# A change to a kernel

A Trainium2 kernel in raw Bass. Each change is traced through the code before it is run; then its result is given, and at the end why.

## The inputs

From the reference program:

~~~python
D_MODEL = 1024
BATCH = 1
SEQ = 256
DEPTH = 1
CHUNK = 64
N_META = 16
Q_BLOCK = 128
ROPE_THETA = 10000.0
NORM_EPS = 1e-6
NEG_INF = -1e30
FOX_HEADS = 8
FOX_HEAD_DIM = 64
DSA_HEADS = 8
Q_RANK = 256
KV_RANK = 128
QK_NOPE_DIM = 64
QK_ROPE_DIM = 32
V_HEAD_DIM = 64
IDX_HEADS = 4
IDX_HEAD_DIM = 64
IDX_ROPE_DIM = 32
IDX_TOPK_MAX = 256
N_EXPERTS = 32
TOP_K = 4
D_EXPERT = D_MODEL
SWIGLU_ALPHA = 1.702
SWIGLU_LIMIT = 7.0
EXPERT_BLOCK = 128
FOX_WIDTH = FOX_HEADS * FOX_HEAD_DIM
DSA_WIDTH = DSA_HEADS * V_HEAD_DIM
IN_SPLITS = (FOX_WIDTH, FOX_WIDTH, FOX_WIDTH, FOX_HEADS, Q_RANK, KV_RANK, QK_ROPE_DIM, IDX_HEAD_DIM, IDX_HEADS, D_MODEL, D_MODEL)
D_IN = sum(IN_SPLITS)
kernel_name = 'hybrid_fox_dsa_moe_meta_layer'
_drawn_inputs = setup_inputs
def setup_inputs(seed: int = 0) -> dict:
    key = jax.random.key(seed)
    ks = jax.random.split(key, 24)
    f32 = jnp.float32
    L = DEPTH
    def nrm(k, shape, scale):
        return jax.random.normal(k, shape, f32) * scale
    def gain(k, shape):
        return 1.0 + 0.02 * jax.random.normal(k, shape, f32)
    return {
        'x': nrm(ks[0], (BATCH, SEQ, D_MODEL), 1.0),
        'meta_tokens': nrm(ks[1], (N_META, D_MODEL), 1.0),
        'norm_mix_g': gain(ks[2], (L, D_MODEL)),
        'w_in': nrm(ks[3], (L, D_MODEL, D_IN), D_MODEL ** -0.5),
        'b_forget': nrm(ks[4], (L, FOX_HEADS), 0.1),
        'q_norm_g': gain(ks[5], (L, Q_RANK)),
        'w_uq': nrm(ks[6], (L, Q_RANK, DSA_HEADS * (QK_NOPE_DIM + QK_ROPE_DIM)), Q_RANK ** -0.5),
        'kv_norm_g': gain(ks[7], (L, KV_RANK)),
        'w_uk': nrm(ks[8], (L, DSA_HEADS, QK_NOPE_DIM, KV_RANK), KV_RANK ** -0.5),
        'w_uv': nrm(ks[9], (L, DSA_HEADS, KV_RANK, V_HEAD_DIM), KV_RANK ** -0.5),
        'w_qidx': nrm(ks[10], (L, Q_RANK, IDX_HEADS * IDX_HEAD_DIM), Q_RANK ** -0.5),
        'kidx_ln_g': gain(ks[11], (L, IDX_HEAD_DIM)),
        'kidx_ln_b': nrm(ks[12], (L, IDX_HEAD_DIM), 0.02),
        'w_branch_a': nrm(ks[13], (L, FOX_WIDTH, D_MODEL), FOX_WIDTH ** -0.5),
        'w_branch_b': nrm(ks[14], (L, DSA_WIDTH, D_MODEL), DSA_WIDTH ** -0.5),
        'w_out': nrm(ks[15], (L, D_MODEL, D_MODEL), D_MODEL ** -0.5),
        'norm_ffn_g': gain(ks[16], (L, D_MODEL)),
        'w_router': nrm(ks[17], (L, D_MODEL, N_EXPERTS), D_MODEL ** -0.5),
        'b_router': nrm(ks[18], (L, N_EXPERTS), 0.01),
        'w_gate_up': nrm(ks[19], (L, N_EXPERTS, D_MODEL, 2 * D_EXPERT), D_MODEL ** -0.5),
        'b_gate_up': nrm(ks[20], (L, N_EXPERTS, 2 * D_EXPERT), 0.01),
        'w_down': nrm(ks[21], (L, N_EXPERTS, D_EXPERT, D_MODEL), D_EXPERT ** -0.5),
        'b_down': nrm(ks[22], (L, N_EXPERTS, D_MODEL), 0.01),
        'norm_final_g': gain(ks[23], (D_MODEL,)),
    }
def setup_inputs(seed=0):
    import zlib
    import numpy as np
    out = dict(_drawn_inputs(seed))
    spreads = {}
    factors = {'kv_norm_g': 3.241, 'b_gate_up': 8.0, 'b_down': 8.0, 'norm_final_g': 2.904}
    for name, (base, spread) in spreads.items():
        noise = np.random.default_rng([zlib.crc32(name.encode()), seed]).standard_normal(out[name].shape)
        drawn = base * np.exp(spread * noise) if base else spread * noise
        out[name] = jnp.asarray(drawn.astype(out[name].dtype))
    for name, factor in factors.items():
        out[name] = (out[name] * factor).astype(out[name].dtype)
    return out
~~~

## The kernel

This version passes the check below. Parts that the changes do not touch are left out, as marked.

~~~python
import concourse.bass as bass
from concourse import mybir
from contextlib import ExitStack
P = 128
D = 1024
SEQ = 256
META = 16
KEYS = META + SEQ
CH = D // P
HEADS = 8
HD = 64
NOPE, ROPE = 64, 32
QK = NOPE + ROPE
QRANK, KVRANK = 256, 128
IH, ID = 4, 64
TOPK_SEL = 64
EXPERTS, TOPK = 32, 4
ARENA = 31800
CAP = 64
PAIRS = EXPERTS // 2
RCOLS = EXPERTS + 2
EPS = 1e-6
NEG = -1e30
RANK0 = 1000.0
TAKEN = -3e38
C_QA, C_KA, C_VA, C_MID = 0, 512, 1024, 1536
MID = 8 + QRANK + KVRANK + ROPE + ID + IH
C_GA = C_MID + MID
C_GB = C_GA + D
D_IN = C_GB + D
M_F, M_CQ, M_CKV, M_KR, M_KI, M_IW = 0, 8, 264, 392, 424, 488
TILES = [(P, META), (P, META + P), (META, 0)]
WIDTH = [META + P, META + 2 * P]
K_ID, K_LT, K_ONE, K_FM, K_CM, K_IOTA, K_COS, K_SIN = 0, 128, 256, 384, 656, 928, 992, 1040
K_THR = 1088
KCOLS = 1092
SLOT = 2048
NSLOT = 8
MIX_LOADS = 24
GU_ROWS = 4
DN_ROWS = 2 * GU_ROWS
EWIDTH = GU_ROWS * 2 * D
ESLOT = 2 * NSLOT * SLOT // EWIDTH
GU_LOADS = CH // GU_ROWS
EXPERT_LOADS = GU_LOADS + 1
PASS_LOADS = EXPERTS * EXPERT_LOADS
PASS_USES = PASS_LOADS // ESLOT
QUARTERS = 4
QWIDTH = EWIDTH // QUARTERS
UNROLL = 2
TURN_LOADS = 2 * UNROLL * EXPERT_LOADS
TURN_USES = TURN_LOADS // ESLOT
TURNS = PAIRS // UNROLL
KEPT = D // 2 // P
REFILL_END = 3 * ESLOT
LOAD_TURNS = (PASS_LOADS - ESLOT - REFILL_END) // TURN_LOADS
BIAS_TURN = 3
LAST_READ = [("mid", 2)] * 2 + [("ka", 1), ("ka", 3), ("qa", 1), ("qa", 3)] + [("va", 2)] * 2 \
    + [("gate", 2 * m + 1) for m in range(8)] + [("ba", 3)] * 2 + [("bb", 3)] * 2 \
    + [None] * 2 + [("out", 1, 1)] * 2
V_MIX, V_FFN, V_Q, V_KV, V_ROWS = 0, 8, 16, 18, 19
LATENT = 32
# ... lines 63 to 91 left out
def attention_items():
    return [(b, t, 2 * pair + u) for b in range(2) for pair in range(HEADS // 2) for u in range(2) for t in range(2)]
WARM_UP = 3
ROT = 6
def build(nc, x, meta, w_in, b_forget, w_uq, w_uk, w_uv, w_qidx, kln_g, kln_b, w_a, w_b, w_out,
# ... lines 97 to 99 left out
    ALU, ACT, AX = mybir.AluOpType, mybir.ActivationFunctionType, mybir.AxisListType
    JOBS = mixer_jobs()
    JOB = {name: n for n, name in enumerate(JOBS)}
    ITEMS = attention_items()
    ctx = ExitStack()
    with ctx:
        def sb(name, cols, dt=f32):
            return ctx.enter_context(nc.sbuf_tensor(name, [P, cols], dt))
        def sem(name):
            return ctx.enter_context(nc.semaphore(name))
# ... lines 110 to 114 left out
        biasT = sb("biasT", 16 * EXPERTS)
# ... lines 116 to 127 left out
        arena = sb("arena", ARENA)
        at = [0]
        def take(n):
            at[0] += n
            assert at[0] <= ARENA, at[0]
            return arena[:, at[0] - n:at[0]]
# ... lines 134 to 147 left out
        logf = take(4 * 24)
        freed = at[0]
        gaS = take(CH * SEQ)
        gbS = take(CH * SEQ)
        oaT = take(4 * SEQ).rearrange("p (c k) -> p c k", c=4)
        obT = take(4 * SEQ).rearrange("p (c k) -> p c k", c=4)
        at[0] = tail = max(at[0], 15 * D)
        xnT = take(CH * KEYS).rearrange("p (c k) -> p c k", c=CH)
        qcat = take(HEADS * SEQ)
# ... lines 157 to 165 left out
        ukT = take(512)
        assert at[0] - tail >= NSLOT * SLOT
        more = arena[:, tail:tail + NSLOT * SLOT]
        rel = oaT.rearrange("p c k -> p (c k)")[:, 0:3 * KEYS]
        wq = gaS.rearrange("p (c n) -> p c n", c=2)
# ... lines 171 to 183 left out
        pT = [half[:, n * 640:(n + 1) * 640] for half in (pT, late) for n in range(2)]
        logf = logf.rearrange("p (a n) -> p a n", a=4)
        at[0] = 0
        hs = take(2 * D).rearrange("p (t n) -> p t n", t=2)
        gl = take(2 * D)
        hT = gl.rearrange("p (c k) -> p c k", c=CH)
        fin = gl.rearrange("p (t n) -> p t n", t=2)
        gl = gl[:, 0:D]
        xg = take(CH * P).rearrange("p (c j) -> p c j", c=CH)
        braw = arena[0:EXPERTS, at[0]:at[0] + 2 * D]
        spare = arena[:, at[0]:at[0] + D]
        glu, lin, sg, act = [take(512) for _ in range(4)]
        gfin = take(D)
        pick = take(2 * P).rearrange("p (t j) -> p t j", t=2)
        pickg = take(4 * P).rearrange("p (e t j) -> p e t j", e=2, t=2)
        gz = take(2 * EXPERTS).rearrange("p (t e) -> p t e", t=2)
        assert at[0] <= freed
        at[0] = freed
        bdn = take(D)[0:EXPERTS, :]
        yr = take(512)
        pickgT = take(2 * P)
        gT = take(2 * P)[0:EXPERTS, :]
        kept = take(KEPT * D)
        assert at[0] <= tail
        ident = kst[:, K_ID:K_ID + P]
        ltri = kst[:, K_LT:K_LT + P]
        ones = kst[:, K_ONE:K_ONE + P]
        fmask = kst[:, K_FM:K_FM + KEYS]
# ... lines 212 to 216 left out
        psum = ctx.enter_context(nc.psum_tensor("psum", [P, 8 * 512], f32))
        bank = [psum[:, n * 512:(n + 1) * 512] for n in range(8)]
        def banks(a, b):
            return psum[:, a * 512:b * 512]
        s_x = [sem(f"x_tile{t}_loaded") for t in range(3)]
        s_vec = sem("feature_vectors_loaded")
        s_vec2 = sem("latent_vectors_loaded")
        s_idn = sem("identity_loaded")
        s_kst = sem("constants_loaded")
        s_bias = sem("biases_loaded")
        s_mixw = sem("small_mixer_weights_loaded")
        s_btf = sem("biases_transposed")
        s_bT = sem("biases_in_sbuf")
        s_late = sem("late_vectors_loaded")
        s_wr = sem("router_loaded")
# ... lines 232 to 238 left out
        end_loaded = [[sem(f"quarter{q}_of_slot{n}_loaded_for_last_expert") for q in range(QUARTERS - 1)]
                      for n in range(ESLOT)]
        filled = [sem(f"bank{n}_filled") for n in range(ROT)]
        emptied = [sem(f"bank{n}_emptied") for n in range(ROT)]
        s_clear = sem("pool_cleared")
        s_ss = sem("x_squares_summed")
# ... lines 245 to 312 left out
        def job_bank(name):
            return bank[JOB[name] % ROT]
        def fill_begin(pe, name):
            n = JOB[name]
            if n >= ROT:
                pe.wait_ge(emptied[n % ROT], n // ROT)
        def fill_end(last, name):
            last.then_inc(filled[JOB[name] % ROT], 1)
        def wait_filled(eng, name):
            eng.wait_ge(filled[JOB[name] % ROT], JOB[name] // ROT + 1)
        def empty_end(last, name):
            last.then_inc(emptied[JOB[name] % ROT], 1)
        def wait_emptied(eng, name):
            eng.wait_ge(emptied[JOB[name] % ROT], JOB[name] // ROT + 1)
        def slot_done(eng, tb, o):
            idx = GU_LOADS + o
            eng.wait_ge(wide_used[idx % ESLOT], tb * (QUARTERS * TURN_USES) + QUARTERS * (idx // ESLOT + 1))
        def cols(first, n):
            return slice(first, first + n) if isinstance(first, int) else bass.ds(first, n)
        def strided(row, c, j):
            return row.rearrange("q (b p j) -> q b j p", p=P, j=j)[:, c // j, c % j, :]
        def slot(n):
            return ring[:, (n % NSLOT) * SLOT:(n % NSLOT + 1) * SLOT]
        def eslot(k):
            home, n = divmod(k % ESLOT, ESLOT // 2)
            return (ring if home else more)[:, n * EWIDTH:(n + 1) * EWIDTH]
        w_in_v = w_in[0].rearrange("(c p) n -> p c n", p=P)
        def load(sp, n, dst, src):
            if n >= NSLOT:
                wait_filled(sp, LAST_READ[n - NSLOT])
            sp.dma_start(dst, src).then_inc(slot_loaded[n % NSLOT], 16)
        def in_cols(sp, n, col, width):
            load(sp, n, slot(n)[:, 0:CH * width].rearrange("p (c n) -> p c n", c=CH),
                 w_in_v[:, :, col:col + width])
        def in_rows(sp, n, w, row):
            load(sp, n, slot(n).rearrange("p (k n) -> p k n", k=2),
                 w[0, row:row + 2 * P, :].rearrange("(k p) n -> p k n", p=P))
        def vector_rows(eng, dram, row, rows, loaded):
            eng.dma_start(vraw[row:row + rows, :], dram.rearrange("a (c p) -> (a c) p", p=P)).then_inc(loaded, 16)
        @block.sync
        def _(sp):
# ... lines 354 to 373 left out
            for k in range(4):
                in_rows(sp, 20 + k, w_out, 256 * k)
            def gate_up_rows(e, part):
                r = part * GU_ROWS * P
                return w_gu[0, cols(e, 1), r:r + GU_ROWS * P, :].rearrange("e (p j) n -> p (e j n)", j=GU_ROWS)
            def down_rows(e):
                return w_dn[0, cols(e, 1), :, :].rearrange("e (p j) n -> p (e j n)", j=DN_ROWS)
            def rows_of(idx_less, e0):
                m, part = divmod(idx_less, EXPERT_LOADS)
                return gate_up_rows(e0 + m, part) if part < GU_LOADS else down_rows(e0 + m - 1)
            def quarter_of(idx, rows, q, arrived):
                part = slice(q * QWIDTH, (q + 1) * QWIDTH)
                sp.dma_start(eslot(idx)[:, part], rows[:, part]).then_inc(arrived, 16)
            def slot_free(idx, base):
                sp.wait_ge(wide_used[idx % ESLOT], base + QUARTERS * (idx // ESLOT))
            def first_refill(base):
                for idx in range(ESLOT, REFILL_END):
                    for q in range(QUARTERS):
                        sp.wait_ge(wide_used[idx % ESLOT], base + QUARTERS * (idx // ESLOT - 1) + q + 1)
                        quarter_of(idx, rows_of(idx - GU_LOADS, 1), q,
                                   wide_loaded[idx % ESLOT] if q == QUARTERS - 1 else part_loaded[idx % ESLOT])
            def whole_load(idx, base, e0):
                slot_free(idx, base)
                sp.dma_start(eslot(idx), rows_of(idx - GU_LOADS, e0)).then_inc(wide_loaded[idx % ESLOT], 16)
            def last_loads(base):
                for idx in range(PASS_LOADS - ESLOT, PASS_LOADS):
                    if idx == PASS_LOADS - ESLOT:
                        whole_load(idx, base, 1)
                        continue
                    slot_free(idx, base)
                    rows = rows_of(idx - GU_LOADS, 1) if idx < PASS_LOADS - 1 else down_rows(EXPERTS - 1)
                    parts = QUARTERS if idx < PASS_LOADS - 1 else QUARTERS // 2
                    for q in range(parts):
                        quarter_of(idx, rows, q, wide_loaded[idx % ESLOT] if q == parts - 1 else end_loaded[idx % ESLOT][q])
# ... lines 408 to 421 left out
            def mixer_slots_free(first, last):
                for n in range(first, last):
                    job = LAST_READ[MIX_LOADS - NSLOT + n]
                    if job is None:
                        sp.wait_ge(s_half, 1)
                    else:
                        wait_filled(sp, job)
            def last_slot_ahead():
                half = EWIDTH // 2
                rows = gate_up_rows(1, 1)
                sp.dma_start(eslot(3)[:, 0:half], rows[:, 0:half]).then_inc(s_ahead, 16)
                return lambda: sp.dma_start(eslot(3)[:, half:EWIDTH], rows[:, half:EWIDTH]).then_inc(wide_loaded[3], 16)
            sp.wait_ge(s_pv, len(ITEMS) // 4)
            for idx in range(2):
# ... lines 436 to 438 left out
            sp.wait_ge(s_mg, 4)
            sp.dma_start(kept, down_rows(EXPERTS - 1)[:, EWIDTH // 2:EWIDTH]).then_inc(s_kept, 16)
            mixer_slots_free(4, 6)
            second_half = last_slot_ahead()
# ... lines 443 to 487 left out
        def _(sc):
# ... lines 489 to 499 left out
            def copy_out(name, dst, src):
                wait_filled(sc, name)
                empty_end(sc.activation(dst, src, ACT.Copy), name)
            def strips_out(name, dst, width):
                wait_filled(sc, name)
                for j in range(4):
                    ins = sc.activation(dst[0:META, 2, j * width:(j + 1) * width],
                                        job_bank(name)[32 * j:32 * j + META, 0:width], ACT.Copy)
                empty_end(ins, name)
# ... lines 509 to 531 left out
            def two_heads_out(name, dst, k, width):
                wait_filled(sc, name)
                sc.activation(dst[0:64, 2 * k, :], job_bank(name)[0:64, 0:width], ACT.Copy)
                empty_end(sc.activation(dst[0:64, 2 * k + 1, :], job_bank(name)[64:128, 0:width], ACT.Copy), name)
# ... lines 536 to 567 left out
            def output_tile(n):
                sc.wait_ge(s_pv, 2 * n + 2)
                dst = (oaT if n < 2 else obT)[:, 2 * (n % 2):2 * (n % 2) + 2, :]
                sc.activation(dst, bank[6 + n % 2].rearrange("p (c k) -> p c k", c=2), ACT.Copy).then_inc(s_on, 1)
            for i, (b, t, h) in enumerate(ITEMS):
                w = WIDTH[t]
# ... lines 574 to 578 left out
                              accum_out=rk[:, i:i + 1]).then_inc(s_exp, 1)
                if i % 2 == 1:
                    name = ("gate", i // 2)
                    dst = (gaS if i < 16 else gbS)[:, i // 2 % CH, :]
                    wait_filled(sc, name)
                    empty_end(sc.activation(dst, job_bank(name)[:, 0:SEQ], ACT.Sigmoid), name)
                if i % 8 == 3 and i > 8:
                    output_tile(i // 8 - 1)
            output_tile(3)
            sc.dma_start(braw, b_gu[0]).then_inc(s_bias, 16)
            sc.activation(st[:, 60:61], st[:, 61:62], ACT.Sqrt)
            for t in range(2):
                for n in range(2):
                    wait_emptied(sc, ("out", t, n))
                sc.activation(gfin, h1[:, t * D:(t + 1) * D], ACT.Square,
                              accum_out=st[:, 20 + t:21 + t]).then_inc(s_hss, 1)
                sc.wait_ge(s_hms, t + 1)
                sc.activation(st[:, 22 + t:23 + t], st[:, 22 + t:23 + t], ACT.Sqrt).then_inc(s_hsd, 1)
                sc.wait_ge(s_hri, t + 1)
                sc.activation(hs[:, t, :].rearrange("q (b j p) -> q b j p", p=P, j=GU_ROWS),
                              h1[:, t * D:(t + 1) * D].rearrange("q (b p j) -> q b j p", p=P, j=GU_ROWS),
                              ACT.Copy, scale=st[:, 22 + t:23 + t]).then_inc(s_hs, 1)
            sc.dma_start(bdn, b_dn[0]).then_inc(s_bdn, 16)
            sc.dma_start(gfin, norm_final_g.rearrange("(a n) -> a n", a=1).broadcast_to([P, D])).then_inc(s_gfin, 16)
            for t in range(2):
                sc.wait_ge(s_rmx, t + 1)
                sc.activation(rk[:, 64 + 32 * t:96 + 32 * t], rk[:, 32 * t:32 * t + 32], ACT.Exp,
                              bias=st[:, 24 + t:25 + t]).then_inc(s_rex, 1)
            sc.wait_ge(s_btf, 1)
            sc.activation(biasT[:], job_bank(("out", 1, 0)), ACT.Copy).then_inc(s_bT, 1)
            sc.wait_ge(s_np, 1)
            n_pass = sc.value_load(npi[0:1, 0:1], min_val=1, max_val=SEQ // CAP)
            def rows_out(tb, o, home):
                slot_done(sc, tb, o)
                sc.activation(gl.rearrange("q (b j p) -> q b j p", p=P, j=DN_ROWS),
                              banks(home, home + 2).rearrange("q (b p j) -> q b j p", p=P, j=DN_ROWS),
                              ACT.Copy).then_inc(s_gl, 1)
            def sigmoid(x):
                sc.wait_ge(s_glu, x + 1)
                sc.activation(sg, glu, ACT.Sigmoid, scale=1.702).then_inc(s_sig, 1)
            def pick_out(x, home):
                sc.wait_ge(s_pgf, x + 1)
                sc.activation(pickgT, bank[home][:, 0:2 * P], ACT.Copy).then_inc(s_pgt, 1)
            def down_out(tb, o):
                slot_done(sc, tb, o)
                sc.activation(yr, bank[1], ACT.Copy).then_inc(s_y, 1)
            def expert_pair(tb, u, last):
                a = tb * (2 * UNROLL) + 2 * u
# ... lines 627 to 631 left out
                    sigmoid(a + 1)
                down_out(tb, o + 2)
                if not last:
                    sigmoid(a + 1)
                    rows_out(tb, o + 4, 2)
                pick_out(a + 1, 0 if last else 7)
                down_out(tb, o + 3 if last else o + 5)
            with sc.Fori(0, n_pass) as b:
                rows_out(sc.snap(b * TURNS), -1, 6)
                with sc.Fori(0, BIAS_TURN) as j:
                    tb = sc.snap(b * TURNS + j)
                    for u in range(UNROLL):
                        expert_pair(tb, u, False)
                sc.wait_ge(s_gzf, b + 1)
                sc.activation(gT, bank[1][0:EXPERTS, 0:2 * P], ACT.Copy).then_inc(s_gT, 1)
                with sc.Fori(BIAS_TURN, TURNS - 1) as j:
                    tb = sc.snap(b * TURNS + j)
                    for u in range(UNROLL):
                        expert_pair(tb, u, False)
# ... lines 651 to 654 left out
            for t in range(2):
                sc.wait_ge(s_acc[t], n_pass * EXPERTS)
                sc.activation(spare, h1[:, t * D:(t + 1) * D], ACT.Square,
                              accum_out=st[:, 28 + t:29 + t]).then_inc(s_fss, 1)
# ... lines 659 to 663 left out
            for n in range(2):
                col = slice(n * 512, (n + 1) * 512)
                sc.activation(fin[:, 1, col], fin[:, 1, col], ACT.Copy, scale=st[:, 31:32]).then_inc(s_fin1, 1)
                sc.wait_ge(s_fin1, n + 1)
                sc.dma_start(out[0, P:2 * P, col], fin[:, 1, col]).then_inc(s_out, 16)
        @block.vector
        def _(dve):
            v = nc.vector
            chain = [0]
            def link(ins):
                chain[0] += 1
                ins.then_inc(s_dch, 1)
                dve.wait_ge(s_dch, chain[0])
            def scaled(dst, src, vec, cols):
                return v.tensor_tensor(dst, src, vec.unsqueeze(2).broadcast_to([P] + cols), ALU.mult)
            def rope4(dst1, dst2, x1, x2, c, s, tmp):
                a, b_, c_, d_ = tmp
                v.tensor_tensor(a, x1, c, ALU.mult)
                v.tensor_tensor(b_, x2, s, ALU.mult)
                v.tensor_tensor(c_, x1, s, ALU.mult)
                link(v.tensor_tensor(d_, x2, c, ALU.mult))
                v.tensor_tensor(dst1, a, b_, ALU.subtract)
                return v.tensor_tensor(dst2, c_, d_, ALU.add)
            def input_scale(t):
                rows = TILES[t][0]
                dve.wait_ge(s_ss, t + 1)
                v.tensor_scalar(st[:, 3 + t:4 + t], st[:, t:t + 1], 1.0 / D, EPS, ALU.mult, ALU.add).then_inc(s_ms, 1)
                dve.wait_ge(s_sd, t + 1)
                link(v.reciprocal(st[:, 3 + t:4 + t], st[:, 3 + t:4 + t]))
                src = h1[:, t * D:(t + 1) * D] if t < 2 else xs[0:META, 2 * D:3 * D]
                v.tensor_scalar(xs[0:rows, t * D:(t + 1) * D], src, st[0:rows, 3 + t:4 + t], None,
                                ALU.mult).then_inc(s_xs, 1)
            def input_features(t):
                rows, col = TILES[t]
                for n in range(2 if t < 2 else 1):
                    name = ("xT", t, n)
                    wait_filled(dve, name)
                    cs = 4 if t < 2 else CH
                    src = job_bank(name)[:, 0:cs * rows].rearrange("p (c k) -> p c k", c=cs)
                    empty_end(scaled(xnT[:, 4 * n:4 * n + cs, col:col + rows], src,
                                     vT[:, V_MIX + 4 * n:V_MIX + 4 * n + cs], [cs, rows]), name)
# ... lines 705 to 855 left out
            def pick_tile(t, col):
                return v.tensor_tensor(pick[:, t, :].rearrange("p (e j) -> p e j", e=2),
                                       iota.unsqueeze(1).broadcast_to([P, 2, CAP]),
                                       rk3[:, t, col].unsqueeze(2).broadcast_to([P, 2, CAP]), ALU.is_equal)
            def pick_pair(col):
                pick_tile(0, col)
                return pick_tile(1, col)
            def gathered(n):
                for k in range(2):
                    dve.wait_ge(s_gath, n * 2 + (k + 1))
                    scaled(xg[:, 4 * k:4 * k + 4, :], bank[k].rearrange("p (c j) -> p c j", c=4),
                           vT[:, V_FFN + 4 * k:V_FFN + 4 * k + 4], [4, P]).then_inc(s_xg, 1)
# ... lines 868 to 871 left out
            def add_projected(t, n):
                name = ("out", t, n)
                wait_filled(dve, name)
                dst = h1[:, t * D + 512 * n:t * D + 512 * (n + 1)]
                empty_end(v.tensor_tensor(dst, dst, job_bank(name), ALU.add), name)
            def features_out(t, n):
                name = ("hT", t, n)
                wait_filled(dve, name)
                src = job_bank(name).rearrange("p (c k) -> p c k", c=4)
                empty_end(scaled(hT[:, 4 * n:4 * n + 4, t * P:(t + 1) * P], src,
                                 vT[:, V_FFN + 4 * n:V_FFN + 4 * n + 4], [4, P]), name)
            def row_scale(t):
                dve.wait_ge(s_hss, t + 1)
                v.tensor_scalar(st[:, 22 + t:23 + t], st[:, 20 + t:21 + t], 1.0 / D, EPS, ALU.mult,
                                ALU.add).then_inc(s_hms, 1)
                dve.wait_ge(s_hsd, t + 1)
                v.reciprocal(st[:, 22 + t:23 + t], st[:, 22 + t:23 + t]).then_inc(s_hri, 1)
                dve.wait_ge(s_hri, t + 1)
            def choose(t):
                dve.wait_ge(s_rt, t + 1)
                link(v.scalar_tensor_tensor(lg[:, t, :], bank[7 - t][:, 0:EXPERTS], st[:, 22 + t:23 + t],
                                            brt[:], ALU.mult, ALU.add))
                m8 = top8[:, 8 * t:8 * t + 8]
                link(v.max(m8, lg[:, t, :]))
                v.tensor_scalar(st[:, 24 + t:25 + t], m8[:, 0:1], -1.0, None, ALU.mult).then_inc(s_rmx, 1)
                link(v.memset(m8[:, 4:8], 3e38))
                link(v.match_replace(wk[:, 32 * t:32 * t + 32], m8, lg[:, t, :], TAKEN))
                v.tensor_scalar(msk[:, 32 * t:32 * t + 32], wk[:, 32 * t:32 * t + 32], TAKEN / 2, None,
                                ALU.is_lt).then_inc(s_mask, 1)
                dve.wait_ge(s_mask, t + 1)
            def rank_tile(t):
                dve.wait_ge(s_rank, t + 1)
                v.scalar_tensor_tensor(rk3[:, t, 0:EXPERTS], bank[7][:, 64 + 32 * t:96 + 32 * t], RANK0,
                                       msk[:, 32 * t:32 * t + 32], ALU.add, ALU.mult).then_inc(s_rkt, 1)
                dve.wait_ge(s_rkt, t + 1)
                pick_tile(t, slice(0, 2)).then_inc(s_pick0, 1)
            add_projected(0, 0)
            add_projected(0, 1)
# ... lines 910 to 919 left out
            choose(1)
            rank_tile(1)
            link(v.tensor_reduce(st[:, 48:49], bank[7][:, 128:160], AX.X, ALU.max))
            link(v.tensor_tensor(st[:, 52:56], thr, st[:, 48:49].broadcast_to([P, SEQ // CAP]), ALU.is_lt))
            link(v.tensor_reduce(st[:, 49:50], st[:, 52:56], AX.X, ALU.add))
            v.tensor_copy(npi[:], st[:, 49:50]).then_inc(s_np, 1)
            link(v.tensor_scalar(rk3[:, :, EXPERTS:RCOLS], rk3[:, :, 0:2], -float(CAP), None, ALU.add))
            dve.wait_ge(s_np, 1)
            n_pass = dve.value_load(npi[0:1, 0:1], min_val=1, max_val=SEQ // CAP)
            dve.wait_ge(s_bT, 1)
            bias = biasT[:].rearrange("p (m e) -> p m e", e=EXPERTS)
            STEPS, GATE_STEPS = 3, 4
            TURN_STEPS = 2 * UNROLL * STEPS
            PASS_STEPS = GATE_STEPS + EXPERTS * STEPS + 1
            def gate_weights(mlink):
                dve.wait_ge(s_rex, 2)
                mlink(v.tensor_tensor(ex, ex, msk, ALU.mult))
                mlink(v.tensor_reduce(st[:, 26:28], ex.rearrange("p (t e) -> p t e", t=2), AX.X, ALU.add))
                mlink(v.reciprocal(st[:, 26:28], st[:, 26:28]))
                mlink(v.tensor_tensor(gt3, ex.rearrange("p (t e) -> p t e", t=2),
                                      st[:, 26:28].unsqueeze(2).broadcast_to([P, 2, EXPERTS]), ALU.mult))
                v.tensor_scalar(gz, gt3, st[:, 50:51], None, ALU.mult)
            def expert_steps(first):
                step = [0]
                def mlink(ins):
                    step[0] += 1
                    ins.then_inc(s_moe, 1)
                    dve.wait_ge(s_moe, first + step[0])
                return mlink
            def picks(mlink, g, pair):
                for e in range(2):
                    for t in range(2):
                        ins = v.tensor_tensor(pickg[:, e, t, :].rearrange("p (d j) -> p d j", d=2),
                                              pick[:, t, e * CAP:(e + 1) * CAP].unsqueeze(1).broadcast_to([P, 2, CAP]),
                                              gt3[:, t, cols(pair + e, 1)].unsqueeze(2).broadcast_to([P, 2, CAP]),
                                              ALU.mult)
                ins.then_inc(s_pkg, 1)
                dve.wait_ge(s_pkg, g + 1)
                pick_pair(cols(pair + 2, 2)).then_inc(s_pick, 1)
                dve.wait_ge(s_pick, g + 1)
            def clamped(mlink, x, e):
                rows = banks(4, 6).rearrange("p (m j) -> p m j", m=8)
                def with_bias(dst, src, m):
                    return v.tensor_tensor(dst.rearrange("p (m j) -> p m j", m=8), src,
                                           bias[:, m:m + 8, cols(e, 1)].broadcast_to([P, 8, CAP]), ALU.add)
                dve.wait_ge(s_tf, x + 1)
                mlink(with_bias(glu, rows[:, :, 0:CAP], 0))
                v.tensor_scalar(glu, glu, 7.0, None, ALU.min).then_inc(s_glu, 1)
                with_bias(lin, rows[:, :, CAP:2 * CAP], 8).then_inc(s_lin, 1)
                dve.wait_ge(s_lin, x + 1)
                mlink(v.tensor_scalar(lin, lin, 7.0, -7.0, ALU.min, ALU.max))
            def activated(mlink, x):
                dve.wait_ge(s_sig, x + 1)
                mlink(v.scalar_tensor_tensor(lin, lin, 1.0, glu, ALU.add, ALU.mult))
                v.tensor_tensor(act, lin, sg, ALU.mult).then_inc(s_act, 1)
            def add_rows(x):
                for t in range(2):
                    dve.wait_ge(s_sc, x * 2 + (t + 1))
                    half = h1[:, t * D:(t + 1) * D]
                    v.tensor_tensor(half, half, banks(4 + 2 * t, 6 + 2 * t), ALU.add).then_inc(s_acc[t], 1)
                for t in range(2):
                    dve.wait_ge(s_acc[t], x + 1)
# ... lines 982 to 992 left out
                add_rows(x)
                if not last:
                    gathered(g + 1)
                    clamped(mlink, x + 1, pair + 1)
                    activated(mlink, x + 1)
                add_rows(x + 1)
            with dve.Fori(0, n_pass) as b:
                gathered(b * PAIRS)
                mlink = expert_steps(dve.snap(b * PASS_STEPS))
                gate_weights(mlink)
                with dve.Fori(0, BIAS_TURN) as j:
                    tb = dve.snap(b * TURNS + j)
                    mlink = expert_steps(dve.snap(b * PASS_STEPS + j * TURN_STEPS + GATE_STEPS))
                    for u in range(UNROLL):
                        expert_pair(mlink, tb, u, j, False)
                for t in range(2):
                    dve.wait_ge(s_bm, b * 2 + (t + 1))
                    half = h1[:, t * D:(t + 1) * D]
                    v.tensor_tensor(half, half, banks(4 + 2 * t, 6 + 2 * t), ALU.add).then_inc(s_ba[t], 1)
                for t in range(2):
                    dve.wait_ge(s_ba[t], b + 1)
# ... lines 1014 to 1032 left out
            for n in range(2):
                col = slice(n * 512, (n + 1) * 512)
                v.scalar_tensor_tensor(fin[:, 0, col], h1[:, n * 512:(n + 1) * 512], st[:, 30:31], gfin[:, col],
                                       ALU.mult, ALU.mult).then_inc(s_fin, 1)
        @block.tensor
        def _(pe):
            mm = nc.tensor.matmul
            tr = nc.tensor.transpose
            def loaded(n):
                pe.wait_ge(slot_loaded[n % NSLOT], 16 * (n // NSLOT + 1))
            def used(last, n):
                last.then_inc(wide_used[n % ESLOT], 1)
            def win(n, width=256):
                return slot(n)[:, 0:CH * width].rearrange("p (c n) -> p c n", c=CH)
            pe.wait_ge(s_clear, 2)
            for _ in range(WARM_UP):
# ... lines 1049 to 1057 left out
            def input_rows(t):
                rows = TILES[t][0]
                pe.wait_ge(s_xs, t + 1)
                for n in range(2 if t < 2 else 1):
                    name = ("xT", t, n)
                    fill_begin(pe, name)
                    for c in range(4 if t < 2 else CH):
                        ins = tr(job_bank(name)[:, c * rows:(c + 1) * rows],
                                 xs[0:rows, t * D + (4 * n + c) * P:t * D + (4 * n + c + 1) * P],
                                 ident[0:rows, 0:rows])
                    fill_end(ins, name)
# ... lines 1069 to 1089 left out
            def meta_strips(name, width, weight):
                fill_begin(pe, name)
                chunks = CH if weight(0, 1) is not None else 1
                for c in range(chunks):
                    for j in range(4):
                        lhs = xnT[:, c, 0:META] if chunks > 1 else ckvT[:, 0:META]
                        ins = mm(job_bank(name)[32 * j:32 * j + META, 0:width], lhs, weight(j, c),
                                 start=c == 0, stop=c == chunks - 1)
                fill_end(ins, name)
# ... lines 1099 to 1106 left out
            def feature_major(name, s, k, cols, width):
                fill_begin(pe, name)
                loaded(s)
                for c in range(CH):
                    ins = mm(job_bank(name)[:, 0:width], win(s)[:, c, k * P:(k + 1) * P],
                             xnT[:, c, cols:cols + width], start=c == 0, stop=c == CH - 1)
                fill_end(ins, name)
# ... lines 1114 to 1147 left out
            FT = job_bank("FT")
# ... lines 1149 to 1173 left out
            def fox_values(t):
                name = ("va", t)
                rows, col = TILES[t]
                fill_begin(pe, name)
                for s in range(2):
                    loaded(6 + s)
                    for c in range(CH):
                        ins = mm(job_bank(name)[:, s * 256:(s + 1) * 256], xnT[:, c, col:col + rows],
                                 win(6 + s)[:, c, :], start=c == 0, stop=c == CH - 1)
                fill_end(ins, name)
# ... lines 1184 to 1236 left out
            def transposed(i):
                b, t, h = ITEMS[i]
                name = ("PT", i)
                fill_begin(pe, name)
                pe.wait_ge(s_pn, i + 1)
                for k in range(t + 1):
                    tr(job_bank(name)[:, k * P:(k + 1) * P], pr[:, i % 3, META + k * P:META + (k + 1) * P],
                       ident)
                fill_end(tr(job_bank(name)[0:META, 256:384], pr[:, i % 3, 0:META], ident), name)
# ... lines 1246 to 1302 left out
            def project(t, n, c0, c1):
                name = ("out", t, n)
                if c0 == 0:
                    fill_begin(pe, name)
                for c in range(c0, c1):
                    if t == 0 and n == 0 and c % 2 == 0:
                        pe.wait_ge(s_mg, c // 2 + 1)
                        loaded(20 + c // 2)
                    w = slot(20 + c // 2).rearrange("p (k n) -> p k n", k=2)[:, c % 2, :]
                    ins = mm(job_bank(name), gaS[:, c, t * P:(t + 1) * P], w[:, n * 512:(n + 1) * 512],
                             start=c == 0, stop=c == CH - 1)
                if c1 == CH:
                    fill_end(ins, name)
                return ins
            def residual_features(t, n):
                name = ("hT", t, n)
                fill_begin(pe, name)
                wait_emptied(pe, ("out", t, n))
                for c in range(4):
                    ins = tr(job_bank(name)[:, c * P:(c + 1) * P],
                             strided(h1[:, t * D:(t + 1) * D], 4 * n + c, GU_ROWS), ident)
                fill_end(ins, name)
            def route(t, n):
                wait_emptied(pe, ("hT", t, n))
                wrv = wr[:].rearrange("p (c e) -> p c e", c=CH)
                for c in range(4 * n, 4 * n + 4):
                    ins = mm(bank[7 - t][:, 0:EXPERTS], hT[:, c, t * P:(t + 1) * P], wrv[:, c, :],
                             start=c == 0, stop=c == CH - 1)
                if n == 1:
                    ins.then_inc(s_rt, 1)
            def gather(k):
                for c in range(4):
                    for t in range(2):
                        ins = mm(bank[k][:, c * P:(c + 1) * P], hs[:, t, (4 * k + c) * P:(4 * k + c + 1) * P],
                                 pick[:, t, :], start=t == 0, stop=t == 1)
                ins.then_inc(s_gath, 1)
            def gather_first(t, k):
                for c in range(4):
                    ins = mm(bank[k][:, c * P:(c + 1) * P], hs[:, t, (4 * k + c) * P:(4 * k + c + 1) * P],
                             pick[:, t, :], start=t == 0 and c == 0, stop=t == 1 and c == 3)
                if t == 1:
                    ins.then_inc(s_gath, 1)
# ... lines 1345 to 1352 left out
            project(1, 0, 4, 6)
            residual_features(0, 1)
            project(1, 0, 6, 8)
            project(1, 1, 4, 6)
            pe.wait_ge(s_wr, 16)
            route(0, 0)
            route(0, 1)
            residual_features(1, 0)
            project(1, 1, 6, 8)
            def bias_features(m0):
                for m in range(m0, m0 + 8):
                    h, c = divmod(m, CH)
                    ins = tr(job_bank(("out", 1, 0))[:, m * EXPERTS:(m + 1) * EXPERTS],
                             strided(braw[:, h * D:(h + 1) * D], c, DN_ROWS), ident[0:EXPERTS, 0:EXPERTS])
                return ins
            last_jobs = {JOB[name] % ROT: name for name in JOBS[-ROT:]}
            pe.wait_ge(s_bias, 16)
            wait_emptied(pe, ("out", 1, 0))
            bias_features(0)
            pe.wait_ge(s_mask, 1)
            mk = [rk[:, 192 + 32 * t:224 + 32 * t] for t in range(2)]
            rb = bank[7]
            mm(rb[:, 64:96], ltri, mk[0], start=True, stop=True)
            mm(rb[:, 96:160], ones, mk[0].unsqueeze(1).broadcast_to([P, 2, EXPERTS]), start=True,
               stop=False).then_inc(s_rank, 1)
            route(1, 0)
            residual_features(1, 1)
            pe.wait_ge(s_pick0, 1)
            pe.wait_ge(s_hs, 1)
            wait_emptied(pe, last_jobs[0])
            gather_first(0, 0)
            wait_emptied(pe, last_jobs[1])
            route(1, 1)
            gather_first(0, 1)
            pe.wait_ge(s_mask, 2)
            mm(rb[:, 96:128], ltri, mk[1], start=False, stop=False)
            mm(rb[:, 128:160], ones, mk[1], start=False, stop=True).then_inc(s_rank, 1)
            bias_features(8).then_inc(s_btf, 1)
            pe.wait_ge(s_pick0, 2)
            pe.wait_ge(s_hs, 2)
            gather_first(1, 0)
            pe.wait_ge(s_np, 1)
            n_pass = pe.value_load(npi[0:1, 0:1], min_val=1, max_val=SEQ // CAP)
            gather_first(1, 1)
            for n in range(2, ROT):
                wait_emptied(pe, last_jobs[n])
            def features(x):
                pe.wait_ge(s_gl, x + 1)
                for m in range(CH):
                    ins = tr(bank[4 + m // 4][:, (m % 4) * P:(m % 4 + 1) * P], gl[:, m * P:(m + 1) * P], ident)
                ins.then_inc(s_tf, 1)
            def arrived(tb, o):
                idx = GU_LOADS + o
                pe.wait_ge(wide_loaded[idx % ESLOT], tb * (16 * TURN_USES) + 16 * (idx // ESLOT + 1))
                if ESLOT <= idx < REFILL_END and parts[0] is not None:
                    pe.wait_ge(part_loaded[idx % ESLOT], parts[0] + 48 * (idx // ESLOT))
            def gate_up(tb, o, e, home, fresh, between):
                for c in range(CH):
                    k, j = divmod(c, GU_ROWS)
                    if c % 4 == 0 and fresh is not None:
                        pe.wait_ge(s_xg, fresh + (c // 4 + 1))
                    if j == 0:
                        arrived(tb, o + k)
                        if o + k == GU_LOADS - 1 and e == 1:
                            pe.wait_ge(s_ahead, ahead[0])
                    idx = GU_LOADS + o + k
                    for n in range(2):
                        for h in range(2):
                            ins = mm(bank[home + n][h * CAP:(h + 1) * CAP, :], xg[:, c, e * CAP:(e + 1) * CAP],
                                     eslot(idx)[:, (2 * j + h) * D + n * 512:(2 * j + h) * D + (n + 1) * 512],
                                     start=c == 0, stop=c == CH - 1)
                    used(ins, idx)
                    if c == 3 and between is not None:
                        between()
            def pick_rows(x, e, home=7):
                for t in range(2):
                    ins = tr(bank[home][:, t * P:(t + 1) * P], pickg[:, e, t, :], ident)
                ins.then_inc(s_pgf, 1)
            def down_chunk(c, w, first, last):
                for n in range(2):
                    ins = mm(bank[1][n * CAP:(n + 1) * CAP, :], act[:, c * CAP:(c + 1) * CAP],
                             w[:, n * 512:(n + 1) * 512], start=first, stop=last)
                return ins
            def down(tb, o, x):
                pe.wait_ge(s_act, x + 1)
                arrived(tb, o)
                idx = GU_LOADS + o
                for c in range(CH):
                    ins = down_chunk(c, eslot(idx)[:, c * D:(c + 1) * D], c == 0, c == CH - 1)
                    if c % 2 == 1:
                        used(ins, idx)
            def scatter(x):
                pe.wait_ge(s_pgt, x + 1)
                pe.wait_ge(s_y, x + 1)
                for t in range(2):
                    for n in range(2):
                        ins = mm(bank[4 + 2 * t + n], pickgT[n * CAP:(n + 1) * CAP, t * P:(t + 1) * P],
                                 yr[n * CAP:(n + 1) * CAP, :], start=True, stop=True)
                    ins.then_inc(s_sc, 1)
# ... lines 1452 to 1456 left out
                def first_features():
                    pe.wait_ge(s_pkg, g + 1)
                    features(x)
                def second_features():
                    pe.wait_ge(s_acc[0], x + 1)
                    features(x + 1)
# ... lines 1463 to 1475 left out
            def end_quarter(idx, q, b):
                n = idx % ESLOT
                parts = QUARTERS if n < ESLOT - 1 else QUARTERS // 2
                if q < parts - 1:
                    pe.wait_ge(end_loaded[n][q], b * 16 + 16)
                elif q == parts - 1:
                    pe.wait_ge(wide_loaded[n], b * (16 * PASS_USES) + 16 * PASS_USES)
            def last_pair(tb, b):
# ... lines 1484 to 1488 left out
                for c in range(CH):
# ... lines 1490 to 1493 left out
                    for n in range(2):
                        for h in range(2):
                            ins = mm(bank[2 + n][h * CAP:(h + 1) * CAP, :], xg[:, c, CAP:2 * CAP],
                                     eslot(idx)[:, (2 * j + h) * D + n * 512:(2 * j + h) * D + (n + 1) * 512],
                                     start=c == 0, stop=c == CH - 1)
# ... lines 1499 to 1521 left out
                    if c % 2 == 0:
                        end_quarter(idx, c // 2, b)
                    used(down_chunk(c, eslot(idx)[:, c * D:(c + 1) * D], False, c == KEPT - 1), idx)
                for t in range(2):
                    pe.wait_ge(s_acc[t], x + 1)
                scatter(x + 1)
                pe.wait_ge(s_pick, g + 1)
                gather(0)
                gather(1)
            pe.wait_ge(s_bT, 1)
            with pe.Fori(0, n_pass) as b:
                x = pe.snap(b * EXPERTS)
                ahead[0] = pe.snap(b * 16 + 16)
                fine = pe.snap(b * (48 * (REFILL_END // ESLOT - 1)))
                gate_up(pe.snap(b * TURNS), -GU_LOADS, 0, 6, x, None)
                parts[0] = fine
                with pe.Fori(0, BIAS_TURN) as j:
                    tb = pe.snap(b * TURNS + j)
                    for u in range(UNROLL):
                        expert_pair(tb, u)
                parts[0] = None
                for t in range(2):
                    ins = tr(bank[1][0:EXPERTS, t * P:(t + 1) * P], gz[:, t, :], ident)
                ins.then_inc(s_gzf, 1)
                pe.wait_ge(s_bdn, 16)
# ... lines 1547 to 1549 left out
                for t in range(2):
                    for n in range(2):
                        ins = mm(bank[4 + 2 * t + n], gT[:, t * P:(t + 1) * P], bdn[:, n * 512:(n + 1) * 512],
                                 start=True, stop=True)
                    ins.then_inc(s_bm, 1)
# ... lines 1555 to 1561 left out
                for t in range(2):
                    pe.wait_ge(s_acc[t], x + EXPERTS)
                    pe.wait_ge(s_ba[t], b + 1)
_INS = ['x', 'meta_tokens', 'w_in', 'b_forget', 'w_uq', 'w_uk', 'w_uv', 'w_qidx', 'kidx_ln_g', 'kidx_ln_b',
# ... lines 1566 to 1579 left out
    for t, (rows, col) in enumerate(TILES):
# ... lines 1581 to 1584 left out
def kernel(**inputs):
# ... lines 1586 to 1591 left out
    for name in _INS:
        a = _np.ascontiguousarray(inputs[name])
        arrays[f"in_{name}"] = a
        aps[name] = nc.dram_tensor(f"in_{name}", a.shape, _mybir.dt.from_np(a.dtype), kind="ExternalInput").ap()
    consts = _constants(_np)
    arrays["consts"] = consts
    aps["consts"] = nc.dram_tensor("consts", consts.shape, _mybir.dt.float32, kind="ExternalInput").ap()
    out = nc.dram_tensor("out", (1, SEQ, D), _mybir.dt.float32, kind="ExternalOutput").ap()
# ... lines 1600 to 1607 left out
~~~

## The check

Each version is built for the chip and then run in the instruction-level simulator with its race detector on. The run must end, and the outputs must be finite and agree with the reference within bounds. A version can fail by a data race, a semaphore race, a deadlock, NaN or inf, wrong values, a read of memory that it has not written, or a refusal by the build. The simulator fills memory that was never written with NaN and refuses most reads of bytes that still belong to an earlier tile. The race detector takes semaphore waits and drains, with what follows from them, as order. Queue order serves between TensorE's matmuls and transposes, except in the row-tile case below; on another engine it does not order a compute instruction's write after an earlier compute instruction's read, whatever the distance. It also counts as data races, when nothing orders them, two engines on one PSUM bank and 32-partition quadrant, reads included; two matmuls from different row tiles of one tiling mode into one bank and quadrant; and two Pool instructions in which different Q7 cores both read or both write the same 16 partitions, the cores being counted from each operand's start partition. A wait on an engine's compute instruction covers its earlier compute instructions. Most reads of SBUF or PSUM bytes last written under another tensor's name are refused, padding included.

## Change 1, to the kernel above

~~~diff
--- before.py
+++ after.py
@@ -190,7 +190,6 @@
         fin = gl.rearrange("p (t n) -> p t n", t=2)
         gl = gl[:, 0:D]
         xg = take(CH * P).rearrange("p (c j) -> p c j", c=CH)
-        braw = arena[0:EXPERTS, at[0]:at[0] + 2 * D]
         spare = arena[:, at[0]:at[0] + D]
         glu, lin, sg, act = [take(512) for _ in range(4)]
         gfin = take(D)
@@ -199,7 +198,9 @@
         gz = take(2 * EXPERTS).rearrange("p (t e) -> p t e", t=2)
         assert at[0] <= freed
         at[0] = freed
-        bdn = take(D)[0:EXPERTS, :]
+        rows = take(D)
+        bdn = rows[0:EXPERTS, :]
+        braw = [rows[32 * n:32 * n + EXPERTS, :] for n in (1, 2)]
         yr = take(512)
         pickgT = take(2 * P)
         gT = take(2 * P)[0:EXPERTS, :]
@@ -585,7 +586,6 @@
                 if i % 8 == 3 and i > 8:
                     output_tile(i // 8 - 1)
             output_tile(3)
-            sc.dma_start(braw, b_gu[0]).then_inc(s_bias, 16)
             sc.activation(st[:, 60:61], st[:, 61:62], ACT.Sqrt)
             for t in range(2):
                 for n in range(2):
@@ -598,14 +598,14 @@
                 sc.activation(hs[:, t, :].rearrange("q (b j p) -> q b j p", p=P, j=GU_ROWS),
                               h1[:, t * D:(t + 1) * D].rearrange("q (b p j) -> q b j p", p=P, j=GU_ROWS),
                               ACT.Copy, scale=st[:, 22 + t:23 + t]).then_inc(s_hs, 1)
+            for n in range(2):
+                sc.dma_start(braw[n], b_gu[0, :, n * D:(n + 1) * D]).then_inc(s_bias, 16)
             sc.dma_start(bdn, b_dn[0]).then_inc(s_bdn, 16)
             sc.dma_start(gfin, norm_final_g.rearrange("(a n) -> a n", a=1).broadcast_to([P, D])).then_inc(s_gfin, 16)
             for t in range(2):
                 sc.wait_ge(s_rmx, t + 1)
                 sc.activation(rk[:, 64 + 32 * t:96 + 32 * t], rk[:, 32 * t:32 * t + 32], ACT.Exp,
                               bias=st[:, 24 + t:25 + t]).then_inc(s_rex, 1)
-            sc.wait_ge(s_btf, 1)
-            sc.activation(biasT[:], job_bank(("out", 1, 0)), ACT.Copy).then_inc(s_bT, 1)
             sc.wait_ge(s_np, 1)
             n_pass = sc.value_load(npi[0:1, 0:1], min_val=1, max_val=SEQ // CAP)
             def rows_out(tb, o, home):
@@ -638,6 +638,8 @@
                 down_out(tb, o + 3 if last else o + 5)
             with sc.Fori(0, n_pass) as b:
                 rows_out(sc.snap(b * TURNS), -1, 6)
+                sc.wait_ge(s_btf, b + 1)
+                sc.activation(biasT[:], bank[1], ACT.Copy).then_inc(s_bT, 1)
                 with sc.Fori(0, BIAS_TURN) as j:
                     tb = sc.snap(b * TURNS + j)
                     for u in range(UNROLL):
@@ -926,7 +928,6 @@
             link(v.tensor_scalar(rk3[:, :, EXPERTS:RCOLS], rk3[:, :, 0:2], -float(CAP), None, ALU.add))
             dve.wait_ge(s_np, 1)
             n_pass = dve.value_load(npi[0:1, 0:1], min_val=1, max_val=SEQ // CAP)
-            dve.wait_ge(s_bT, 1)
             bias = biasT[:].rearrange("p (m e) -> p m e", e=EXPERTS)
             STEPS, GATE_STEPS = 3, 4
             TURN_STEPS = 2 * UNROLL * STEPS
@@ -1000,6 +1001,7 @@
                 gathered(b * PAIRS)
                 mlink = expert_steps(dve.snap(b * PASS_STEPS))
                 gate_weights(mlink)
+                dve.wait_ge(s_bT, b + 1)
                 with dve.Fori(0, BIAS_TURN) as j:
                     tb = dve.snap(b * TURNS + j)
                     mlink = expert_steps(dve.snap(b * PASS_STEPS + j * TURN_STEPS + GATE_STEPS))
@@ -1359,16 +1361,14 @@
             route(0, 1)
             residual_features(1, 0)
             project(1, 1, 6, 8)
-            def bias_features(m0):
-                for m in range(m0, m0 + 8):
+            def bias_features():
+                for m in range(2 * CH):
                     h, c = divmod(m, CH)
-                    ins = tr(job_bank(("out", 1, 0))[:, m * EXPERTS:(m + 1) * EXPERTS],
-                             strided(braw[:, h * D:(h + 1) * D], c, DN_ROWS), ident[0:EXPERTS, 0:EXPERTS])
-                return ins
+                    part = slice(32 * (h + 1), 32 * (h + 1) + EXPERTS)
+                    ins = tr(bank[1][:, m * EXPERTS:(m + 1) * EXPERTS], strided(braw[h], c, DN_ROWS),
+                             ident[part, part])
+                ins.then_inc(s_btf, 1)
             last_jobs = {JOB[name] % ROT: name for name in JOBS[-ROT:]}
-            pe.wait_ge(s_bias, 16)
-            wait_emptied(pe, ("out", 1, 0))
-            bias_features(0)
             pe.wait_ge(s_mask, 1)
             mk = [rk[:, 192 + 32 * t:224 + 32 * t] for t in range(2)]
             rb = bank[7]
@@ -1387,7 +1387,6 @@
             pe.wait_ge(s_mask, 2)
             mm(rb[:, 96:128], ltri, mk[1], start=False, stop=False)
             mm(rb[:, 128:160], ones, mk[1], start=False, stop=True).then_inc(s_rank, 1)
-            bias_features(8).then_inc(s_btf, 1)
             pe.wait_ge(s_pick0, 2)
             pe.wait_ge(s_hs, 2)
             gather_first(1, 0)
@@ -1528,12 +1527,13 @@
                 pe.wait_ge(s_pick, g + 1)
                 gather(0)
                 gather(1)
-            pe.wait_ge(s_bT, 1)
             with pe.Fori(0, n_pass) as b:
                 x = pe.snap(b * EXPERTS)
                 ahead[0] = pe.snap(b * 16 + 16)
                 fine = pe.snap(b * (48 * (REFILL_END // ESLOT - 1)))
                 gate_up(pe.snap(b * TURNS), -GU_LOADS, 0, 6, x, None)
+                pe.wait_ge(s_bias, 32)
+                bias_features()
                 parts[0] = fine
                 with pe.Fori(0, BIAS_TURN) as j:
                     tb = pe.snap(b * TURNS + j)
~~~

### Trace

1. The hunks in order.
 - Arena view: `braw = arena[0:EXPERTS, at[0]:at[0] + 2 * D]` is removed. `spare` keeps its offset.
 - Arena after `freed`: `rows = take(D)`; `bdn` is partitions 0:32 and `braw` becomes two views on partitions 32:64 and 64:96, each 1024 columns.
 - Scalar: the early load of `b_gu` is removed. Two loads, each adding 16 to `s_bias`, come after the `hs` tiles and before the `bdn` load.
 - Scalar: the wait on `s_btf` and the copy into `biasT` move from before the pass loop into it, after `rows_out(..., -1, 6)`. The source becomes `bank[1]` and the count `b + 1`.
 - Vector: the wait on `s_bT` moves into the pass loop, after `gate_weights`, with count `b + 1`.
 - Tensor: `bias_features` does all 16 transposes into `bank[1]`, from `braw[h]`, with `ident[part, part]`. Its two early calls, the `s_bias` 16 wait, the `wait_emptied` on `("out", 1, 0)` and the `s_bT` wait are removed. One call per pass follows the first `gate_up`.

2. Space. `take(D)` is the same 1024 columns as before, so every later offset is unchanged. Index 1 gives rows 32 to 63 and index 2 gives rows 64 to 95, inside 128. The source `b_gu[0, :, n * D:(n + 1) * D]` is [32, 1024], which matches each view. There is no overlap between `bdn` and `braw`.

3. Who else owns those bytes? `freed` is where `gaS` starts, and `project` reads `gaS` for the output projection. The new loads are issued after both trips of the `hs` loop. Trip t = 1 passes `wait_emptied(sc, ("out", t, n))` for n = 0, 1, and trip t = 0 does so for its own pair. Emptying means that Vector added the bank, which needs `fill_end` after the last `project` matmul. So all four projections have finished reading `gaS` before the loads. The `bdn` load, next in line, rests on the same waits. The views are all of `arena`, so no other tensor's name is involved.

4. Does `wait_ge(s_bias, 32)` mean that both loads have landed? Two DMAs add 16 each and nothing else printed adds to `s_bias`, so 32 needs every increment of both. Later passes find 32 still standing, and the data is not rewritten in the printed lines.

5. Is `bank[1]` free when the transposes start? In pass 0 it holds the gather from `gather_first(1, 1)`. Vector reads it in `gathered(b * PAIRS)` with k = 1 and then adds to `s_xg`. The first `gate_up` has `fresh = x`; at c = 4 it executes `pe.wait_ge(s_xg, fresh + (c // 4 + 1))`, value 2 in pass 0. One pass adds 2 for each of 16 pairs, 32 in total, so pass 1 waits for 34. Both Vector reads are over before `bias_features`. That `gate_up` writes banks 6 and 7 only.

6. Does a cycle arise? Scalar runs `rows_out` for banks 6 and 7, which needs `wide_used` from `gate_up`, already issued ahead of the transposes. Then Scalar waits for `s_btf` = 1, then copies and adds to `s_bT`. Vector needs `s_rex` 2 in `gate_weights`, which Scalar supplies before its pass loop, then `s_bT` = 1. Tensor waits only on `s_xg` (Vector, before its `s_bT` wait), on loads and on `s_bias`. Each edge points backwards, so nothing waits in a circle.

7. Is `bank[1]` overwritten while Scalar copies it? The next printed Tensor writer is `down`, behind `pe.wait_ge(s_act, x + 1)`. `s_act` comes from Vector after `clamped`, which lies behind Vector's `s_bT` wait in program order, and that follows the copy. The body of `expert_pair` is partly left out, but `features` uses banks 4 and 5 and `pick_rows` defaults to bank 7. In a second pass the copy rewrites `biasT`; `s_btf` = 2 follows an `s_xg` wait on Vector's `gathered`, which Vector issues after its previous `bias` reads, so that is ordered.

8. The removed waits. The bank of `("out", 1, 0)` is no longer borrowed for the bias, so the removed `wait_emptied` and `s_bT` waits guarded only that loan; `wait_emptied(pe, last_jobs[n])` still covers all six rotating banks.

9. Operands of the transposes. `tr(out, in_, identity)` has `in_` [32, 128] on partitions 32:64 for h = 0 and 64:96 for h = 1. `ident[part, part]` is the matching diagonal block on the same partitions, so the operands agree and the identity is correct. The output is [128, 32] in fp32, at columns 32m, up to 16 * 32 = 512: exactly one bank. Start partitions 32 and 64 are legal row positions.

10. What does the start partition select in the array? The Trainium skill's TensorE page says that the row of the tile position comes from where the SBUF operands start. Trips m = 0 to 7 contract over 32 rows in row tile 32; m = 8 to 15 contract over 32 rows in row tile 64. Both sets use the same 32-row tiling. Before the change all 16 had `braw` at partition 0, a single row tile.

11. Where do the two sets write? Every trip writes all 128 partitions of `bank[1]`: m = 7 columns 224:256, m = 8 columns 256:288. That is the same bank and all four quadrants, though at disjoint columns. The skill's PSUM page says that different row tiles may not access one bank at the same time, that software must order them, and that two such writes into one bank and quadrant raise a collision; it keys the hazard by bank and quadrant, not address.

12. Is there order between m = 7 and m = 8? The loop body is only `h, c`, `part` and `ins = tr(...)`; no wait lies inside, and the sole increment is `ins.then_inc(s_btf, 1)` after m = 15. Queue order does not serve across row tiles under the check. By contrast `scatter`, which alternates row starts 0 and 64 through `pickgT[n * CAP:(n + 1) * CAP, ...]`, sends each n to its own bank, `bank[4 + 2 * t + n]`. The suspicion stands: an unordered pair of TensorE writes from row tiles 32 and 64 into bank 1.

13. Weighing. Bytes, counts, bank hand-over and waits all close. The row-tile pair occurs on every schedule, in pass 0, before any output depends on it, and no printed line orders it. The values themselves would be right if the writes landed. The forecast is a data race reported on `bank[1]` between the h = 0 and h = 1 transposes.

Verdict before the run: it fails with a data race (chance of passing: 5 in 100).

### Result

The version failed with a data race.

~~~text
PsumBankConflict: PSUM bank conflict (core 0): PE WRITE(psum) and the earlier PE WRITE(psum) both use PSUM bank 1, partitions 0-31, and nothing orders them: the earlier instruction is PE instruction #774 and engine PE is only synchronized with PE instructions through #734. PSUM collision: two Tensor Engine matmuls from different row tiles (stationary operands at SBUF partitions 32 and 64, tiling mode 32x128) write the same PSUM bank quadrant (partitions 0-127 and 0-127) without ordering. The PE array runs different row tiles of one tiling mode concurrently; on trn2 this is NRT error 1004 (PSUM_COLLISION) at 4 or more fp32 columns per matmul and silently wrong sums at 1-2 columns.
Prior Instruction I-3787 :  PE Matmult out=[dt.float32@psum_set+736:[[4096, 128], [1, 32]]] in=[dt.float32@kst_set+34976:[[1092, 32], [1, 32]], dt.float32@arena_set+1026747:[[31800, 32], [8, 128]]] start_tensor_calc=True stop_tensor_calc=True is_transpose=True tile_size=(32, 128) tile_position=(32, 0) 
Current Instruction I-3788 :  PE Matmult out=[dt.float32@psum_set+768:[[4096, 128], [1, 32]]] in=[dt.float32@kst_set+69952:[[1092, 32], [1, 32]], dt.float32@arena_set+2044340:[[31800, 32], [8, 128]]] start_tensor_calc=True stop_tensor_calc=True is_transpose=True tile_size=(32, 128) tile_position=(64, 0) 
~~~

## Trying a fix

Step 12 already found this fault. In the message, prior I-3787 is m = 7 (output offset 736, `tile_position=(32, 0)`), and current I-3788 is m = 8 (offset 768, position (64, 0)); PE is synchronized only through #734, short of #774. A completion wait between the halves can supply order.

~~~diff
--- before.py
+++ after.py
@@ -639,5 +639,5 @@
             with sc.Fori(0, n_pass) as b:
                 rows_out(sc.snap(b * TURNS), -1, 6)
-                sc.wait_ge(s_btf, b + 1)
+                sc.wait_ge(s_btf, b * 2 + 2)
                 sc.activation(biasT[:], bank[1], ACT.Copy).then_inc(s_bT, 1)
                 with sc.Fori(0, BIAS_TURN) as j:
@@ -1362,7 +1362,10 @@
             residual_features(1, 0)
             project(1, 1, 6, 8)
-            def bias_features():
+            def bias_features(b):
                 for m in range(2 * CH):
                     h, c = divmod(m, CH)
+                    if m == CH:
+                        ins.then_inc(s_btf, 1)
+                        pe.wait_ge(s_btf, b * 2 + 1)
                     part = slice(32 * (h + 1), 32 * (h + 1) + EXPERTS)
                     ins = tr(bank[1][:, m * EXPERTS:(m + 1) * EXPERTS], strided(braw[h], c, DN_ROWS),
@@ -1534,5 +1537,5 @@
                 gate_up(pe.snap(b * TURNS), -GU_LOADS, 0, 6, x, None)
                 pe.wait_ge(s_bias, 32)
-                bias_features()
+                bias_features(b)
                 parts[0] = fine
                 with pe.Fori(0, BIAS_TURN) as j:
~~~

The increment on m = 7 covers the earlier h = 0 transposes, and the wait before m = 8 puts every row-64 write after them. Each pass now adds 2 to `s_btf`, so Tensor waits for 2b + 1 and Scalar for 2b + 2. Tensor's wait needs only its own earlier work, so no cycle arises. A count slip or a fault hidden in left-out lines remains possible; a pass is likely. Chance of passing: 88 in 100.

The patched version passed the check.

The run confirms that order between the two sets of transposes satisfies the check, and that the moved loads, waits and copy pass with it; the patched version was not run on a chip. The patch cures the fault. It gives up the overlap of the two sets: Tensor waits inside its own queue for m = 7 once in each pass. The hand-over of `bank[1]` and the rest of change 1 are kept.

## Why change 1 failed

The rule: two TensorE writes from different row tiles of one tiling mode into one PSUM bank and quadrant need explicit order, which the Trainium skill's PSUM page leaves to software. Before the change one row tile protected the sixteen transposes: `braw` and `ident` were both read from partition 0. On a chip the fault is real too: the page gives the collision error from 4 fp32 columns up, and each transpose writes 32.

The trace in hindsight. Steps 10 to 12 decided it, and they hold: two row tiles, one bank, no wait at the boundary. Step 12's contrast holds as well: `bank[4 + 2 * t + n]` gives each row half its own bank. Step 7 rested partly on left-out lines of `expert_pair`, as it stated. The first run stopped at the collision; the patched version passed, so the hand-overs in steps 5 to 7 held in the check, with the counts of `s_btf` changed to two in each pass. How many passes the run took is not printed, so what those steps say of a second pass rests on the code.

To carry over. When a change moves matmul or transpose operands to new start partitions, list the row tile, bank and quadrants of the TensorE writes that no wait or drain orders: two writes from different row tiles of one tiling mode must not share a bank and quadrant without a wait or an explicit drain between them, even at disjoint columns.
